# A change to a kernel

A Trainium2 kernel in raw Bass. Each change is traced through the code before it is run; then its result is given, and at the end why.

## The inputs

From the reference program:

~~~python
D_MODEL = 1024
BATCH = 1
SEQ = 256
DEPTH = 2
MEM_LEN = 256
HEAD_DIM = 64
EPS = 1e-6
A_WIDTH = D_MODEL // 2
A_HEADS = A_WIDTH // HEAD_DIM
MOBA_BLOCK = 256
MOBA_TOPK = 3
MOBA_QCHUNK = 64
B_HEADS = 4
B_VW = D_MODEL // 4
B_DV = B_VW // B_HEADS
B_DK = B_DV // 2
B_KW = B_HEADS * B_DK
GATE_RANK = 16
GATE_TEMP = 16.0
GLA_CHUNK = 64
M_WIDTH = D_MODEL // 4
M_HEADS = 4
M_DH = M_WIDTH // M_HEADS
IN_SPLITS = (A_WIDTH, A_WIDTH, A_WIDTH, A_WIDTH,
             B_KW, B_KW, B_VW, B_VW, GATE_RANK,
             M_WIDTH, M_WIDTH)
IN_PROJ = sum(IN_SPLITS)
DEPTH_2 = 1
HG_HEADS = 8
HG_KDIM = 128
HG_VDIM = 128
HG_CHUNK = 64
HG_WIDTH_K = HG_HEADS * HG_KDIM
HG_WIDTH_V = HG_HEADS * HG_VDIM
MLA_HEADS = 8
MLA_Q_RANK = 384
MLA_KV_RANK = 256
MLA_NOPE = 128
MLA_ROPE = 64
MLA_VDIM = 128
MLA_QK_DIM = MLA_NOPE + MLA_ROPE
ROPE_THETA = 10000.0
Q_BLOCK = 128
N_BRANCH = 2
IN_COLS = sum(IN_SPLITS_2)
N_GROUPS = 8
EXPERTS_PER_GROUP = 8
TOP_K_IN_GROUP = 2
EXPERT_FF = 512
def setup_inputs(seed=0):
    out = dict(first_inputs(seed))
    for name, value in second_inputs(seed + 1).items():
        if name != "x":
            out[name + "_2"] = value
    return out
def setup_inputs(seed=0):
    import zlib
    import numpy as np
    out = dict(_drawn_inputs(seed))
    spreads = {}
    factors = {'g_pre': 4.266,
     'g_q_moba': 3.509,
     'g_k_moba': 7.122,
     'g_gla_out': 5.162,
     'g_mem': 8.0,
     'g_q_mem': 8.0,
     'g_k_mem': 7.326,
     'attn_norm_w_2': 3.013,
     'hg_out_norm_w_2': 21.8,
     'mla_q_norm_w_2': 8.0,
     'mla_kv_norm_w_2': 8.0,
     'router_group_b_2': 32.232,
     'router_expert_b_2': 46.352,
     'final_norm_w_2': 8.084,
     'hg_lower_bound_2': 4.0,
     'ffn_norm_w_2': 8.0,
     'router_group_w_2': 4.666,
     'router_expert_w_2': 4.92,
     'expert_w1_2': 4.604,
     'expert_w3_2': 4.298,
     'expert_w2_2': 4.328}
    for name, (base, spread) in spreads.items():
        noise = np.random.default_rng([zlib.crc32(name.encode()), seed]).standard_normal(out[name].shape)
        drawn = base * np.exp(spread * noise) if base else spread * noise
        out[name] = __import__('jax').numpy.asarray(drawn.astype(out[name].dtype))
    for name, factor in factors.items():
        out[name] = (out[name] * factor).astype(out[name].dtype)
    return out
~~~

## The kernel

This version passes the check below. Parts that the changes do not touch are left out, as marked.

~~~python
from collections import deque
from contextlib import ExitStack, nullcontext
import concourse.bass as bass
from concourse import mybir
F32 = mybir.dt.float32
I32 = mybir.dt.int32
F32R = mybir.dt.float32r
ALU = mybir.AluOpType
ACTF = mybir.ActivationFunctionType
AXX = mybir.AxisListType.X
D = 1024
NE = 64
# ... lines 13 to 26 left out
for _n, _w in [("U", 512), ("UX", 256), ("MB", 128), ("Dm", 384), ("CM", 384), ("HM", 4), ("invf", 32),
               ("ident", 128), ("Lt", 128), ("ones", 128), ("places", 32), ("seats", 32), ("tie", 64), ("S4", 32), ("eps", 1), ("one", 1)]:
    CS[_n] = (_at, _at + _w)
    _at += _w
NCS, MIXERS = _at, CS["ident"][0]
EXP_LN = "natural_log_exp_and_others"
SILU = "silu_and_others"
SIGMOID = "sigmoid_and_others"
TABLES = {ACTF.Exp: EXP_LN, ACTF.Ln: EXP_LN, ACTF.Silu: SILU, ACTF.Sin: SILU, ACTF.Sigmoid: SIGMOID}
# ... lines 36 to 42 stand in the diff
NRW = 6
GROUPS = ((0, 512), (2, 256), (3, 256))
def regions():
    for lev, blk in LEV:
        for a in range(0, 128, blk):
            yield lev, a, a + blk // 2, blk // 2
# ... lines 49 to 56 left out
    def mark(self, sem, *names):
        n = self.count[sem.name] = self.count.get(sem.name, 0) + 1
        self.newest = (sem, n)
        for k in names:
            if self.dry:
                assert k not in self.value, k
                self.value[k] = (sem, n)
            else:
                assert self.value[k] == (sem, n), k
        return sem
# ... lines 67 to 70 left out
    def at(self, *name):
        return (None, 0) if self.dry else self.value[name]
# ... lines 73 to 79 left out
    def wait_ge(self, sem, value):
        if sem is not None and self.met.get(sem.name, 0) < value:
            self.met[sem.name] = value
            self.e.wait_ge(sem, value)
class Nothing:
    def then_inc(self, sem, by):
        return self
# ... lines 87 to 96 left out
    def __init__(self, pool, only=None):
        self.pool, self.only, self.value = pool, only, None
# ... lines 99 to 104 left out
class Job:
    def __init__(self, engine, length, step, after, behind, takes, gives, spare, table, rank, n):
        self.engine, self.length, self.step, self.takes, self.gives = engine, length, step, takes, gives
        self.spare, self.table, self.rank, self.n = spare, table, rank, n
        self.after, self.behind, self.then, self.follow, self.left = after, behind, [], [], 0
        self.started = self.ended = None
class Plan:
    BEHIND = {"PE": 200, "ACT": 140, "DVE": 115, "SP": 3000}
    def __init__(self):
        self.jobs, self.order = [], {"PE": [], "ACT": [], "DVE": [], "SP": []}
        self.free = {"bank": deque((b, 0) for b in range(8)), "sq": deque(("sq", i, 0) for i in range(2)),
# ... lines 116 to 152 left out
    def run(self):
# ... lines 154 to 160 left out
        busy, table = dict.fromkeys(self.order, 0), [None]
# ... lines 162 to 208 left out
def streams(A):
    def rows(w):
# ... lines 211 to 235 left out
def order_of_work(uses):
    P = Plan()
    P.pieces, P.ends, P.final, P.scores = [], {}, {}, {}
    parts = []
    for u, (kind, _, k, n, _) in enumerate(uses):
# ... lines 241 to 250 left out
    done, hi, lo, used, cursor = {}, [], [], [], [0]
    def pe(length, *step, **more):
        return P.job("PE", length, *step, **more)
    def act(length, *step, **more):
        return P.job("ACT", length, *step, **more)
    def dve(length, *step, **more):
        return P.job("DVE", length, *step, **more)
    def a(n):
        return 55 + 0.84 * n
    def v(n):
        return 60 + 1.07 * n
# ... lines 262 to 265 left out
    TURN, TINY, TINY_ACT, GAP = 109, 195, 240, 60
    def bank(only=None):
        return Place("bank", only)
# ... lines 269 to 312 left out
    def piece(lhs, k, jobs, first, final, after=(), takes=(), spare=0):
# ... lines 314 to 320 left out
        P.final[lhs] = p
        return used[-1]
    def mult(lhs, jobs, ready):
        bs = banks(1 + max(j[3] for j in jobs))
        at = [(t, c0, n, bs[b], o) for t, c0, n, b, o in jobs]
        for k in range(8):
            one = piece(lhs, k, at, k == 0, k == 7, after=[done["T", ready, k // 2 * 2]], takes=bs if k == 0 else (), spare=1)
        return bs, one
    def turn(n, k2, *after, hi=()):
        B = bank()
# ... lines 331 to 338 left out
    def stats(n, *after):
        G = Place("row")
        after = {0: [load("x"), loads["x1"]], "mem": [load("mem")]}.get(n, []) + list(after)
# ... lines 342 to 344 left out
        done["rstd", n] = dve(5 * TINY, "stats end", n, after=[three], gives=[G])
    def heads(l, what, bs, final):
        n = 256 if what in ("qm", "mk") else 512
        rows = "mem" if what == "mk" else l
        sq, nt = [Place("sq"), Place("sq")], [Place("nt"), Place("nt")]
        more = 2 * a(256) if n == 256 else 0
        one = act(more + 2 * a(n), "heads sq", l, what, bs, sq, after=[final, done["rstd", rows] if more else None], takes=sq,
                  table=SILU if what == "qm" else None)
        G = Place("heads")
        two = dve(2 * v(n) + 2 * TINY, "heads sum", l, what, sq, after=[one, done["rstd", rows]], takes=[G], gives=sq)
        three = act(2 * TINY_ACT, "heads root", l, what, after=[two], table=EXP_LN)
        four = dve(4 * TINY + 2 * v(n), "heads norm", l, what, bs, nt, after=[three], takes=nt, gives=[G, *bs])
        for t in range(2):
            B = bank()
            five = pe(n // 128 * TURN + GAP, "turn k", l, what, t, nt[t], B, after=[four], takes=[B], gives=[nt[t]])
            done[what, l, t] = act(a(n), "turn k", l, what, t, nt[t], B, after=[five], gives=[B])
        return one
    def attention(at, n, after):
        kind = at[0]
# ... lines 364 to 366 left out
        for i in range(n):
            if i % 2 == 0:
                pair = banks(2)
                scores = pe({"mem": 4 * 216, "moba": 2 * 330, "mla": 2 * 650 + 660}[kind] + GAP, "score pair", at, i, *pair,
# ... lines 371 to 373 left out
            if kind == "mem":
                one = dve(v(512), "scores", at, i, B, after=[scores])
                two = act(2 * a(256) + 300, "exp", at, i, after=[one, turned[i - nP] if i >= nP else None], gives=[B],
                          table=EXP_LN)
            else:
                one = dve(v(384) + v(128) + v(256), "scores", at, i, B, after=[scores, exps[i - 2] if i >= 2 else None],
                          gives=[B])
                two = act(a(128) + a(256) + 350, "exp", at, i, after=[one, turned[i - nP] if i >= nP else None], table=EXP_LN)
            exps.append(two)
            C = bank()
            three = pe(wide // 128 * TURN + GAP, "turn p", at, i, C, after=[two], takes=[C])
            turned.append(three)
            four = act(a(wide), "turn p", at, i, C, after=[three, valued[i - 2] if i >= 2 else None], gives=[C])
            O = bank()
            five = pe((4 if kind == "mem" else 3) * 220 + GAP, "values", at, i, O, after=[four, *after(-1)], takes=[O])
# ... lines 389 to 391 left out
    def gla(l):
        kept = []
        for t in range(2):
            DX, B, E, K, P0, P1, O = bank(), bank(), Place("E"), Place("K"), bank(), bank(), bank()
            Q = [Place("Q") for _ in range(4)]
            sq, G = Place("sq"), Place("gla")
            one = pe(2 * r(512) + 2 * r(128) + GAP, "gla decay", l, t, DX, B, after=[done["lf", l], done["kb", l], done["matrices"], *kept], takes=[DX, B], spare=1)
            two = act(a(512) + 2 * a(128), "gla exp", l, t, DX, B, E, after=[one, done.get(("kx", l))], takes=[E], gives=[B, DX],
                      table=EXP_LN)
            three = dve(3 * v(512) + v(128 if t == 0 else 512), "gla scale", l, t, E, K, Q,
                        after=[two, done["kb", l]], takes=[K, Q[0], Q[1]])
            done["kx" if t == 0 else "qx", l] = three
            four = pe(f(512) + 250 + GAP, "gla near", l, t, P0, P1, E, K, Q, after=[three], takes=[P0, P1], gives=[Q[0], Q[1]],
# ... lines 405 to 412 left out
            else:
                CX = bank()
                nine = pe(f(512) + GAP, "gla cross", l, CX, after=[three], takes=[CX])
                more = [act(a(512), "gla cross", l, CX, after=[nine], gives=[CX])]
            ten = pe((4 if t == 0 else 8) * 200 + GAP, "gla out", l, t, O, after=[eight, done["vb", l], *more], takes=[O])
            eleven = act(a(256), "gla sq", l, t, O, sq, after=[ten], takes=[sq])
            twelve = dve(v(256) + TINY, "gla sum", l, t, sq, after=[eleven], takes=[G], gives=[sq])
            thirteen = act(2 * TINY_ACT, "gla root", l, t, after=[twelve], table=EXP_LN)
            done["ob", l, t] = dve(4 * TINY + 2 * v(256), "gla norm", l, t, O, after=[thirteen, done["gb", l], done["rstd", "mem"]],
                                   gives=[O, G])
# ... lines 423 to 433 stand in the diff
                three = act(3 * 430, "decay log", l, sq, after=[two], table=EXP_LN)
                done["lf", l] = dve(3 * v(256), "decay end", l, sq, after=[three], gives=sq)
            elif q == "qkv":
                bs, final = mult(("h", l), [(None, 0, 128, 0, 0), (None, 128, 128, 0, 256), (0, 256, 256, 1, 0),
                                            (1, 256, 256, 1, 256)], l)
                done["vb", l] = act(2 * a(256), "qkv out", l, bs, after=[final, done["rstd", l]], gives=[bs[1]])
                done["kb", l] = dve(v(256) + v(1024), "qkv out", l, bs, after=[final], gives=[bs[0]])
# ... lines 441 to 447 left out
            elif q in ("q", "k", "qm"):
                bs, final = mult(("h", l), PAIR, l)
                first = heads(l, q, bs, final)
                if q == "qm":
                    if l == 0:
                        i = dve(4 * TINY, "sine", 1, after=[P.turns])
                        done["rope"] = act(a(64), "sine", 1, after=[i, first], table=SILU)
                    def there(i, l=l):
                        return [done["qm", l, t] for t in range(2)] + [done["mk", l, t] for t in range(2)] + done["moba", l]
                    done["mem att", l] = attention(("mem", l), 4, there)
                    turn(("o", l), 6, *done["mem att", l])
            elif q in ("ga", "va"):
                bs, final = mult(("h", l), PAIR, l)
                done[q, l] = act(2 * a(512) + (200 if q == "ga" else 0), q + " out", l, bs, after=[final, done["rstd", l]], gives=bs,
                                 table=SILU if q == "ga" else None)
                if l == 0 and q == "ga":
                    i = dve(4 * TINY, "sine", 0, after=[P.turns])
                    i = act(a(64), "sine", 0, after=[i, done["ga", 0]], table=SILU)
# ... lines 466 to 480 left out
        for k0 in (0, 2):
            one = dve(v(512), "gate a", l, k0, after=[done["ga", l], *done["moba", l][2 * k0:2 * k0 + 4]])
            turn(("o", l), k0, one)
        bs = [banks(2) for _ in range(2)]
# ... lines 485 to 501 left out
    two = act(a(1024), "bounds", after=[one], table=SIGMOID)
    bounds = dve(v(1024), "bounds end", after=[two])
    mixers = len(P.jobs)
    def group(half):
        bs, final = mult(("h", 2), PAIR, 2)
        sq, nt = [Place("sq"), Place("sq")], [Place("nt"), Place("nt")]
        one = act(2 * a(580), "f out", half, bs, sq, after=[final, done["rstd", 2]], takes=sq, gives=bs, table=SIGMOID)
        for t in range(2):
            done["fg", half, t] = two = dve(3 * v(512), "forget", half, t, sq[t], nt[t], after=[one, bounds], takes=[nt[t]])
            three = act(2 * a(512), "forget log", half, t, sq[t], after=[two], table=EXP_LN)
# ... lines 512 to 515 left out
        bs, final = mult(("h", 2), PAIR, 2)
        done["v", half] = act(2 * a(512), "i out", half, bs, after=[final, done["rstd", 2]], gives=bs)
        bs, final = mult(("h", 2), [(None, i * 128, 128, i // 2, i % 2 * 256) for i in range(4)], 2)
# ... lines 519 to 521 left out
        bs, final = mult(("h", 2), [(0, 0, n, 0, 0), (1, 0, n, 1, 0)], 2)
# ... lines 523 to 537 left out
    def up_projections():
        rows = [done["fg", g, t] for g in range(2) for t in range(2)]
# ... lines 540 to 606 left out
    B = bank()
# ... lines 608 to 617 left out
    before = P.jobs[mixers:]
    barrier = [P.job(e, 0, "end", "mixers", after=before, rank=9) for e in ("PE", "ACT", "DVE")]
    for half in range(2):
        bs, final = mult(("h", 2), PAIR, 2)
# ... lines 622 to 626 left out
    for name in ("sa", "sb"):
        for half in range(2):
            bs, final = mult(("h", 2), PAIR, 2)
            done[name, half] = act(2 * a(580), "gate out", name, half, bs, after=[final, *barrier], gives=bs, table=SIGMOID)
    h_free = used[-1]
    for half in range(2):
        bs, final = mult(("oa",), PAIR, "oa")
        done["ya", half] = dve(2 * v(512), "branch a", half, bs, after=[final, done["sa", half], *barrier], gives=bs)
    table = act(1, "table", after=[done["sb", 1]], table=EXP_LN)
# ... lines 636 to 643 left out
        bs, final = mult(("om",), PAIR, "om")
# ... lines 645 to 651 left out
        bs, final = mult(("y",), jobs, "y")
# ... lines 653 to 659 left out
    P.logits = bank(5)
    logits = []
    def late(c, k0, n):
        B = [bank() for _ in range(2 if c == 3 else n // 2)]
        one = pe(2 * n * TURN + GAP, "turn x", c, k0, n, B, after=[done["new x", 2, c], used[P.final["om",]]], takes=B)
# ... lines 665 to 669 left out
        logits.append(pe(4 * n * 111 + GAP, "logits", k0, n, P.logits, after=two, takes=[P.logits] if k0 == 0 else [],
# ... lines 671 to 681 left out
    act(2 * TINY_ACT, "mean x", after=[P.jobs[-1]], table=EXP_LN, rank=1)
    parts_x(3, 256)
    before = list(P.jobs)
# ... lines 685 to 687 left out
    P.run()
# ... lines 689 to 691 left out
def program(nc, A, out, cap=CAP):
    with ExitStack() as ctx:
# ... lines 694 to 703 left out
        def mem(kb, cols):
            a = int(kb * 256)
            return arena[:, a:a + cols]
        banks = [ctx.enter_context(nc.psum_tensor(f"ps{i}", [128, 512], F32)) for i in range(8)]
        def ps(B):
            return banks[B[0]]
# ... lines 710 to 722 left out
        pk = mem(136 + MIXERS / 256, NPK)
        late = mem(136 + (MIXERS + NPK) / 256, NCS - MIXERS)
        small = mem(148, 256)
        assert MIXERS + PK["gffn"][0] >= 2048 and NCS + NPK <= 10.75 * 256
        sqb = [mem(196 + 2 * i, 512) for i in range(2)]
        ntb = [mem(201 + 2 * i, 512) for i in range(2)]
# ... lines 729 to 734 stand in the diff
        spread, diag = mem(181, 256), mem(182, 256).rearrange("p (t c) -> p t c", t=2)
        memx = mem(72, 2048).rearrange("p (t d) -> p t d", t=2)
        mTr = rounded("mT_hi", 64, 8, 256), rounded("mT_lo", 96, 8, 256)
        mkT_ = [mem(a, 512).rearrange("p (j s) -> p j s", j=2) for a in (72, 64)]
        mv_ = [mem(a, 512).rearrange("p (t c) -> p t c", t=2) for a in (74, 66)]
        ga = mem(76, 1024).rearrange("p (t c) -> p t c", t=2)
        kbT = mem(80, 256)
        wgu = mem(81, 256)
        rbT = mem(82, 256)
        lfr = rounded("lfb_hi", 83, 2, 128), rounded("lfb_lo", 82, 2, 128)
        vb = mem(84, 512).rearrange("p (t c) -> p t c", t=2)
        gb = mem(86, 512).rearrange("p (t c) -> p t c", t=2)
# ... lines 747 to 805 left out
        SS = {n: sm(2) for n in (0, "mem", 1, 2, "cq", "ckv")}
        EV = {n: sm(2) for n in (0, "mem", 1, 2)}
        R2 = {n: sm(2) for n in (0, "mem", 1, 2)}
        SS["qm"], SS["mk"], SS["q"], SS["k"] = sm(8), sm(8), sm(16), sm(16)
# ... lines 810 to 826 left out
        ident = c("ident")
        assert CS["U"] == (0, 512) and CS["UX"] == (512, 768)
        UU = rounded("U_hi", 136, 1, 768)
        s_cst, s_mem, s_id, s_pk = sem("s_cst"), sem("s_ml"), sem("s_id"), sem("s_pk")
# ... lines 831 to 836 left out
        pe_mult, pe_turn, pe_full, pe_prob, pe_lin = (sem(n) for n in ("pe_mult", "pe_turn", "pe_full", "pe_prob", "pe_lin"))
        pe_moe, pe_x = sem("pe_moe"), sem("pe_x")
        act_hi, act_turned, act_out, act_norm, act_prob, act_lin = (
            sem(n) for n in ("act_hi", "act_turned", "act_out", "act_norm", "act_prob", "act_lin"))
        act_moe = sem("act_moe")
        dve_lo, dve_turned, dve_out, dve_norm, dve_prob, dve_lin = (
            sem(n) for n in ("dve_lo", "dve_turned", "dve_out", "dve_norm", "dve_prob", "dve_lin"))
# ... lines 844 to 850 left out
        mark, at, ever = book.mark, book.at, book.ever
# ... lines 852 to 931 left out
        HEADWISE = {"qm": (4, 256), "mk": (4, 256), "q": (8, 512), "k": (8, 512)}
# ... lines 933 to 946 left out
        def tensor(e):
            w = Waits(e)
            def room(B):
                b, n = B
                w.wait_ge(*ever("outA", b, n - 1))
                w.wait_ge(*ever("outV", b, n - 1))
            def turns(B, src, n, names):
                for j in range(n):
                    i = e.transpose(ps(B)[:, j * 128:j * 128 + 128], src[:, j * 128:j * 128 + 128], ident)
                i.then_inc(mark(pe_turn, ("in", *B), *names), 1)
            for kind, *s in plan.order["PE"]:
                if kind == "mult":
# ... lines 959 to 963 left out
                    for j, (t, c0, n, B, o) in enumerate(jobs):
                        if first and o == 0:
                            room(B)
# ... lines 967 to 978 left out
                elif kind == "turn":
                    n, k2, B = s
                    src = turned(n, k2)[0]
                    w.wait_ge(s_id, 16)
# ... lines 983 to 998 left out
                        w.wait_ge(*at("fin", ("mem", n[1]), 3))
                    else:
                        w.wait_ge(*at("gated", n[1], k2))
                    room(B)
                    for k in range(2):
                        for t in range(2):
# ... lines 1005 to 1010 stand in the diff
                    w.wait_ge(s_gu[l], 16)
                    room(B)
                    for t in range(2):
                        i = e.matmul(ps(B)[:, t * 128:t * 128 + 128], rbT[0:16, t * 128:t * 128 + 128],
                                     wgu[0:16, l * 128:l * 128 + 128], start=True, stop=True)
                    i.then_inc(mark(pe_full, ("in", *B)), 1)
                elif kind == "turn k":
                    l, what, t, nt, B = s
                    w.wait_ge(*at("normed", what, l, t))
                    room(B)
                    turns(B, ntb[nt[1]], HEADWISE[what][1] // 128, [("F", *nt)])
                elif kind == "score pair":
                    a, i, *bs = s
                    j = i // 2
                    rows = slice(0, 64), slice(64, 128)
                    if a[0] == "mem":
                        for what in ("qm", "mk"):
                            w.wait_ge(*at("qkT", what, a[1], 0))
                            w.wait_ge(*at("qkT", what, a[1], 1))
                        room(bs[0])
                        room(bs[1])
                        for t in range(2):
                            for r, B in zip(rows, bs):
# ... lines 1034 to 1037 left out
                    elif a[0] == "moba":
# ... lines 1039 to 1041 left out
                        room(bs[0])
                        room(bs[1])
                        for r, B in zip(rows, bs):
                            e.matmul(ps(B)[:, 0:128], qT[r, j, 0:128], kT1[r, j, 0:128], start=True, stop=True)
                        for r, B in zip(rows, bs):
                            e.matmul(ps(B)[:, 128:384], qT[r, j, 128:256], kT1[r, j, 0:256], start=True, stop=True).then_inc(
                                mark(pe_prob, ("in", *B)), 1)
                    else:
# ... lines 1050 to 1055 left out
                        for h, B in zip((i, i + 1), bs):
                            room(B)
# ... lines 1058 to 1061 left out
                        for r, B in zip(rows, bs):
                            e.matmul(ps(B)[:, 0:128], qpT[r, j, 0:128], kpT[r, 0:128], start=False, stop=True,
                                     skip_group_check=True)
                        for r, B in zip(rows, bs):
                            e.matmul(ps(B)[:, 128:384], qpT[r, j, 128:256], kpT[r, 0:256], start=False, stop=True,
                                     skip_group_check=True).then_inc(mark(pe_prob, ("in", *B)), 1)
                elif kind == "turn p":
# ... lines 1069 to 1071 left out
                    room(B)
                    turns(B, P, P.shape[1] // 128, [("pt", a, i)])
                elif kind == "values":
# ... lines 1075 to 1080 left out
                    room(B)
# ... lines 1082 to 1265 left out
                elif kind == "turn x":
# ... lines 1267 to 1270 left out
                    for t in range(2):
                        w.wait_ge(*at("new x", 2, c_, t))
                        for k in range(n):
# ... lines 1274 to 1276 left out
                            if t and k % each == each - 1:
                                i.then_inc(mark(pe_turn, ("in", *B)), 1)
# ... lines 1279 to 1403 left out
            for ex in range(NE - 1):
# ... lines 1405 to 1411 left out
                if ex == 9:
                    w.wait_ge(*at("mxr"))
                    w.wait_ge(*at("hid", ex - 1))
                    e.transpose(B6[0:1, 0:128], mxr, ident).then_inc(mark(pe_moe, ("worst",)), 1)
# ... lines 1416 to 1486 left out
        def scalar(e):
            w = Waits(e)
            table = [None]
            def use(want):
                if want != table[0]:
                    table[0] = want
                    e.preload_act_table_set(want)
            def run(o, i, f, scale=1.0, **more):
                if f in TABLES:
                    use(TABLES[f])
                return e.activation(o, i, f, scale=scale, **more)
            def copy(o, i, scale=1.0):
                return e.activation(o, i, ACTF.Copy, scale=scale)
# ... lines 1500 to 1502 left out
            def root(what, width, *key):
# ... lines 1504 to 1506 left out
                run(r0, ms, ACTF.Ln).then_inc(mark(act_norm), 1)
                w.wait_ge(*book.newest)
                run(r0, r0, ACTF.Exp, scale=-0.5).then_inc(mark(act_norm, ("r0", *key)), 1)
            def squared(B, sq, heads, dim, *key):
# ... lines 1511 to 1516 left out
                run(o, i, ACTF.Square).then_inc(mark(act_norm, ("squared", *key)), 1)
            use(EXP_LN)
            for kind, *s in plan.order["ACT"]:
                if kind == "stats sum":
                    n, = s
                    if n in (0, "mem"):
                        for arrived in (s_x if n == 0 else [s_mem]):
                            w.wait_ge(arrived, 16)
                        run(oG[:, 0, :], (x if n == 0 else memx)[:, 0, :], ACTF.Square, accum_out=SS[n][:, 0:1]).then_inc(
# ... lines 1526 to 1528 left out
                elif kind == "turn":
# ... lines 1530 to 1542 left out
                    else:
                        copy(hi[:, 0, :], i[:, 0, :], scale=gain[:, 0:1])
                        o = copy(hi[:, 1, :], i[:, 1, :], scale=gain[:, 1:2])
                    o.then_inc(mark(act_turned, ("Thi", n, k2)), 1)
                elif kind == "split":
# ... lines 1548 to 1560 left out
                    (hi, _), src = parts_of(q), columns(u, kp, half, n)
                    if uses[u][0] == "fold":
                        hi = in_runs(hi, n // 128)
                    o = copy(hi, src, scale=p(gain)[:, kp:kp + 1] if gain else 1.0)
                    o.then_inc(mark(act_hi, ("hi", q)), 1)
                elif kind == "gb out":
# ... lines 1567 to 1576 stand in the diff
                    use(EXP_LN)
                    w.wait_ge(s_cst, 48)
                    w.wait_ge(*at("z", l))
                    w.wait_ge(*ever("F", *sq[1][0:2], sq[1][2] - 1))
                    run(az, z, ACTF.Abs).then_inc(mark(act_norm), 1)
                    w.wait_ge(*book.newest)
                    run(az, az, ACTF.Exp, scale=-1.0).then_inc(mark(act_norm), 1)
                    w.wait_ge(*book.newest)
                    run(az, az, ACTF.Ln, bias=c("one")).then_inc(mark(act_norm, ("az", l)), 1)
                elif kind == "qkv out":
# ... lines 1587 to 1589 left out
                    for t in range(2):
                        o = copy(vb[:, t, :], ps(bs[1])[:, t * 256:t * 256 + 256], scale=R2[l][:, t:t + 1])
                    o.then_inc(mark(act_out, ("vb", l), ("outA", *bs[1])), 1)
                elif kind == "heads sq":
                    l, what, bs, sq = s
                    heads, n = HEADWISE[what]
                    if what == "mk":
                        w.wait_ge(*at("rstd", "row", "mem"))
                        for t in range(2):
                            w.wait_ge(*at("in", *bs[t]))
                            copy(mv_[l][:, t, :], ps(bs[t])[:, 256:512], scale=SS["mem"][:, t:t + 1]).then_inc(
                                mark(act_out, ("V", "mem", l, t)), 1)
                    if what == "qm":
                        use(SILU)
                        w.wait_ge(*at("rstd", "row", l))
                        for t in range(2):
                            w.wait_ge(*at("in", *bs[t]))
                            run(gm[:, t, :], ps(bs[t])[:, 256:512], ACTF.Silu, scale=SS[l][:, t:t + 1]).then_inc(
                                mark(act_out, ("gm", l, t)), 1)
                    for t in range(2):
                        squared(bs[t], sq[t], heads, 64, what, l, t)
                        book.also("outA", *bs[t])
# ... lines 1612 to 1614 left out
                elif kind == "ga out":
                    l, bs = s
                    use(SILU)
                    for t in range(2):
                        w.wait_ge(*at("in", *bs[t]))
                        run(ga[:, t, :], ps(bs[t])[:, :], ACTF.Silu, scale=SS[l][:, t:t + 1]).then_inc(
                            mark(act_out, ("ga", l, t), ("outA", *bs[t])), 1)
                elif kind == "va out":
                    l, bs = s
                    w.wait_ge(*at("rstd", "row", l))
                    for t in range(2):
                        w.wait_ge(*at("in", *bs[t]))
                        copy(va[:, t, :], ps(bs[t])[:, :], scale=SS[l][:, t:t + 1]).then_inc(
                            mark(act_out, ("V", "moba", l, t), ("outA", *bs[t])), 1)
                elif kind == "turn k":
                    l, what, t, nt, B = s
                    dst, gain = {"qm": (qmT, f"gqm{l}"), "mk": (mkT_[l], f"gkm{l}"), "q": (qT, f"gqa{l}"),
# ... lines 1632 to 1635 left out
                    copy(dst[:, :, t * 128:t * 128 + 128], ps(B)[:, 0:n * 128].rearrange("p (j s) -> p j s", j=n),
                         scale=g8[what, l] if (what, l) in g8 else p(gain)).then_inc(mark(act_turned, ("qkT", what, l, t), ("outA", *B)), 1)
                elif kind == "exp":
# ... lines 1639 to 1651 left out
                    src = ps(B) if a[0] == "mem" else place(a, i, "S")[0]
                    for j, (t, c0, m) in enumerate(SEGS[a[0]]):
                        o = run(P[:, c0:c0 + m], src[:, c0:c0 + m], ACTF.Exp, bias=nm[:, j:j + 1], accum_out=su[:, j:j + 1])
                    o.then_inc(mark(act_prob, ("exp", a, i), *([("outA", *B)] if a[0] == "mem" else [])), 1)
                elif kind == "turn p":
# ... lines 1657 to 1661 left out
                    copy(T, ps(B)[:, 0:T.shape[1]]).then_inc(mark(act_prob, ("pc", a, i), ("outA", *B)), 1)
                elif kind in ("gla exp", "hg exp"):
                    if kind == "gla exp":
                        l, t, DX, B, E = s
                        scale = 1.0 / 16.0
                    else:
                        g, t, h4, B, E = s
                        scale = 1.0
# ... lines 1670 to 1674 left out
                    run(o[:, 512:640], ps(B)[:, 0:128], ACTF.Exp, scale=-scale).then_inc(
                        mark(act_lin, ("e", *E), ("outA", *B)), 1)
                    if kind == "gla exp":
# ... lines 1678 to 1680 left out
                        run(EXb, ps(DX)[:, 0:128], ACTF.Exp, scale=scale).then_inc(
                            mark(act_lin, ("ex", l, t), ("outA", *DX)), 1)
                elif kind == "hg ex":
# ... lines 1684 to 1690 left out
                    run(scr[3], ps(DX)[:, :], ACTF.Exp).then_inc(mark(act_lin, ("ex2", g, t), ("outA", *DX)), 1)
                elif kind in ("gla collect", "hg collect"):
# ... lines 1693 to 1701 left out
                    o.then_inc(mark(act_lin, far, ("outA", *P1)), 1)
                elif kind == "gla cross":
                    l, CX = s
                    w.wait_ge(*at("in", *CX))
                    copy(attb[2], ps(CX)[:, :]).then_inc(mark(act_lin, ("ax", l), ("outA", *CX)), 1)
                elif kind == "hg cross":
# ... lines 1708 to 1710 left out
                    copy(scr[2], ps(CX)[:, :]).then_inc(mark(act_lin, ("ax2", g), ("outA", *CX)), 1)
# ... lines 1712 to 1723 left out
                elif kind == "sine":
# ... lines 1725 to 1727 left out
                    run((sinT, cosT)[i], rt[:, 128:192], ACTF.Sin).then_inc(mark(act_out, ("rope", i)), 1)
# ... lines 1729 to 1741 left out
                elif kind == "turn x":
                    k, B = s
                    w.wait_ge(*at("in", *B))
                    copy(hT[:, k, :], ps(B)[:, 0:256], scale=p("gffn")[:, k:k + 1]).then_inc(
# ... lines 1746 to 1748 left out
                elif kind == "bounds":
                    w.wait_ge(*at("lb", "gap"))
                    run(lb[:, 0, :], lb[:, 0, :], ACTF.Sigmoid).then_inc(mark(act_out, ("lb", 0)), 1)
                elif kind == "f out":
                    half, bs, sq = s
                    use(SIGMOID)
                    w.wait_ge(*at("rstd", "row", 2))
                    for t in range(2):
# ... lines 1757 to 1759 left out
                        run(sqb[sq[t][1]], ps(bs[t])[:, :], ACTF.Sigmoid, scale=SS[2][:, t:t + 1]).then_inc(
                            mark(act_out, ("f", half, t), ("outA", *bs[t])), 1)
                elif kind == "forget log":
# ... lines 1763 to 1765 left out
                    run(sqb[sq[1]], sqb[sq[1]], ACTF.Ln).then_inc(mark(act_out), 1)
                    w.wait_ge(*book.newest)
                    copy(logs(half, t, slice(0, 512))[0], sqb[sq[1]]).then_inc(mark(act_out, ("lf2 hi", half, t)), 1)
                elif kind == "spread":
                    B, = s
                    w.wait_ge(*at("in", *B))
                    copy(spread, ps(B)[:, 0:256]).then_inc(mark(act_out, ("spread",), ("outA", *B)), 1)
# ... lines 1773 to 1778 left out
                elif kind == "i out":
                    half, bs = s
                    w.wait_ge(*at("r2", 2))
                    for t in range(2):
                        w.wait_ge(*at("in", *bs[t]))
                        copy(v[:, t, half * 512:half * 512 + 512], ps(bs[t])[:, :], scale=R2[2][:, t:t + 1]).then_inc(
                            mark(act_out, ("v", half, t), ("outA", *bs[t])), 1)
                elif kind == "hq silu":
# ... lines 1787 to 1792 left out
                    i.then_inc(mark(act_out, ("hq", half)), 1)
                elif kind == "c sq":
                    what, bs, sq = s
                    n = 384 if what == "cq" else 256
                    for t in range(2):
# ... lines 1798 to 1800 left out
                        run(sqb[sq[t][1]][:, 0:n], ps(bs[t])[:, 0:n], ACTF.Square, accum_out=SS[what][:, t:t + 1]).then_inc(
# ... lines 1802 to 1810 left out
                elif kind == "qn":
# ... lines 1812 to 1815 left out
                    copy(qnT[:, half * 4 + h:half * 4 + h + 2, :].rearrange("p h s -> p (h s)"), ps(B)[:, :],
                         scale=192.0 ** -0.5).then_inc(mark(act_out, ("qn", half * 4 + h), ("outA", *B)), 1)
                elif kind == "turn qp":
                    half, t, nt, B = s
                    w.wait_ge(*at("in", *B))
                    copy(qpT[:, half * 2:half * 2 + 2, t * 128:t * 128 + 128],
                         ps(B)[:, 0:256].rearrange("p (j s) -> p j s", j=2), scale=192.0 ** -0.5).then_inc(
# ... lines 1823 to 1835 left out
                elif kind == "hg gate":
                    half, bs, sq = s
                    use(SILU)
                    for t in range(2):
                        w.wait_ge(*ever("F", *sq[t][0:2], sq[t][2] - 1))
                        w.wait_ge(*at("in", *bs[t]))
                        run(sqb[sq[t][1]], ps(bs[t])[:, :], ACTF.Silu, scale=SS[2][:, t:t + 1]).then_inc(
                            mark(act_out, ("hg silu", half, t), ("outA", *bs[t])), 1)
                elif kind == "gate out":
# ... lines 1845 to 1847 left out
                    for t in range(2):
                        w.wait_ge(*at("in", *bs[t]))
                        run((sa if name == "sa" else sb_)[:, t, half * 512:half * 512 + 512], ps(bs[t])[:, :],
                            ACTF.Sigmoid, scale=SS[2][:, t:t + 1]).then_inc(mark(act_out, (name, t, half), ("outA", *bs[t])), 1)
# ... lines 1852 to 1855 left out
            w.wait_ge(*at("rstd", "row", 3))
# ... lines 1857 to 1862 left out
            run(gx, gx, ACTF.Exp).then_inc(mark(act_moe, ("gx exp",)), 1)
            w.wait_ge(*at("es"))
            run(es, es, ACTF.Exp).then_inc(mark(act_moe, ("es exp",)), 1)
# ... lines 1866 to 1869 left out
            for ex in range(NE):
# ... lines 1871 to 1878 left out
                run(sil[ex % 2], B6[:, 0:128], ACTF.Silu).then_inc(mark(act_moe, ("sil", ex)), 1)
# ... lines 1880 to 1889 left out
            def end_root(t):
                ms, r0 = (o[:, t:t + 1] for o in guess["late"])
                w.wait_ge(*at("ms", "end", t))
                run(r0, ms, ACTF.Ln).then_inc(mark(act_norm), 1)
                w.wait_ge(*book.newest)
                run(r0, r0, ACTF.Exp, scale=-0.5).then_inc(mark(act_norm, ("r0", "end", t)), 1)
# ... lines 1896 to 1901 left out
            for t in range(2):
                w.wait_ge(*at("rstd", "end", t))
                w.wait_ge(*at("weighed", t))
                copy(done_[:, t, 0:512], weighed[:, t, :], scale=SS["end"][:, t:t + 1]).then_inc(mark(act_out, ("out", t, 0)), 1)
            w.wait_ge(*at("flag"))
            over = e.value_load(flagi[0:1, 0:1])
            with e.If(over > 0):
                w.wait_ge(*at("out", 1, 1))
                e.preload_act_table_set(SILU)
                for n in range(2 * NE):
# ... lines 1912 to 1915 left out
                    e.activation(H1s, B4[:, :], ACTF.Silu, scale=SS[3][:, n % 2:n % 2 + 1]).then_inc(fa_silu, 1)
                e.preload_act_table_set(EXP_LN)
                w.wait_ge(fv_sum, 4 * NE)
                for t in range(2):
                    e.activation(mem(188 + 4 * t, 1024), x[:, t, :], ACTF.Square, accum_out=SS["end"][:, t:t + 1]).then_inc(fa_norm, 1)
                ms, r0 = guess["late"]
                w.wait_ge(fv_norm, 1)
                e.activation(r0, ms, ACTF.Ln).then_inc(fa_norm, 1)
                w.wait_ge(fa_norm, 3)
                e.activation(r0, r0, ACTF.Exp, scale=-0.5).then_inc(fa_norm, 1)
            e.end_ifs()
        def vector(e):
            w = Waits(e)
            def copy(o, i):
                return e.tensor_copy(o, i)
# ... lines 1931 to 1954 left out
            def rsqrt(what, ss, *key):
# ... lines 1956 to 1963 left out
                tt(ss, ss, r0, ALU.mult).then_inc(mark(dve_norm, ("rstd", *key)), 1)
# ... lines 1965 to 2001 left out
            for kind, *s in plan.order["DVE"]:
# ... lines 2003 to 2033 left out
                elif kind == "turn":
# ... lines 2035 to 2044 left out
                    o.then_inc(mark(dve_turned, ("T", n, k2), ("outV", *B)), 1)
                elif kind == "split":
                    q, = s
                    u, kp, n, part = plan.pieces[q]
                    hi, lo = parts_of(q)
                    w.wait_ge(*at("hi", q))
                    src, gain = columns(u, kp, part, n), uses[u][4]
                    if uses[u][0] == "fold":
                        o = tt(in_runs(lo, n // 128), src, in_runs(hi.bitcast(F32), n // 128), ALU.subtract)
                    elif gain:
                        o = stt(lo, src, p(gain)[:, kp:kp + 1], hi.bitcast(F32), ALU.mult, ALU.subtract)
# ... lines 2056 to 2065 stand in the diff
                    w.wait_ge(*at("in", *B))
                    for q in sq:
                        w.wait_ge(*ever("F", *q[0:2], q[2] - 1))
                    w.wait_ge(*at("rstd", "row", l))
                    for t in range(2):
                        o = stt(z[:, t * 128:t * 128 + 128], ps(B)[:, t * 128:t * 128 + 128], SS[l][:, t:t + 1], p(f"bz{l}"),
                                ALU.mult, ALU.add)
                    o.then_inc(mark(dve_out, ("z", l), ("outV", *B)), 1)
# ... lines 2074 to 2084 left out
                elif kind == "qkv out":
# ... lines 2086 to 2089 left out
                    stt(qh, bc(ps(bs[0])[:, 0:256], 1, 4), 32.0 ** -0.5, bc(c("HM"), 2, 256), ALU.mult, ALU.mult).then_inc(
                        mark(dve_out, ("qb", l), ("outV", *bs[0])), 1)
                elif kind == "heads sum":
                    l, what, sq = s
                    n, rows = HEADWISE[what][0], "mem" if what == "mk" else l
# ... lines 2095 to 2097 left out
                    w.wait_ge(*at("ev", rows))
                    mean("heads", ss, 64, what, l, eps=EV[rows])
                elif kind == "heads norm":
# ... lines 2101 to 2104 left out
                    for t in range(2):
                        w.wait_ge(*at("outA", *bs[t]))
                        w.wait_ge(*ever("F", *nt[t][0:2], nt[t][2] - 1))
                        tt(heads_of(ntb[nt[t][1]][:, 0:width], n), heads_of(ps(bs[t])[:, 0:width], n),
                           bc(ss[:, t * n:t * n + n], 2, 64), ALU.mult).then_inc(
                            mark(dve_norm, ("normed", what, l, t), ("outV", *bs[t])), 1)
                elif kind == "scores":
# ... lines 2112 to 2122 left out
                    if a[0] != "mem":
# ... lines 2124 to 2130 left out
                        o.then_inc(mark(dve_prob, ("outV", *B)), 1)
                        w.wait_ge(*book.newest)
                    if a[0] == "mem":
                        total(nm, src[:, :].rearrange("p (t m) -> p t m", t=2), ALU.max, negate=True).then_inc(
                            mark(dve_prob, ("mx", a, i), ("outV", *B)), 1)
# ... lines 2136 to 2139 left out
                elif kind == "values":
# ... lines 2141 to 2156 left out
                    o.then_inc(mark(dve_prob, ("fin", a, i), ("outV", *B)), 1)
                elif kind == "gate a":
                    l, k0 = s
                    cs = slice(k0 * 128, k0 * 128 + 256)
                    w.wait_ge(*at("ga", l, 0))
                    w.wait_ge(*at("ga", l, 1))
                    w.wait_ge(*at("fin", ("moba", l), 2 * k0 + 3))
                    tt(oG[:, :, cs], oG[:, :, cs], ga[:, :, cs], ALU.mult).then_inc(mark(dve_prob, ("gated", l, k0)), 1)
# ... lines 2165 to 2200 left out
                elif kind in ("gla collect", "hg collect"):
# ... lines 2202 to 2206 left out
                    tt(att.rearrange("p (h i) -> p h i", h=4), ps(P0)[:, :].rearrange("p (h i) -> p h i", h=4),
                       bc(c("MB"), 1, 4), ALU.mult).then_inc(mark(dve_lin, near, ("outV", *P0)), 1)
# ... lines 2209 to 2212 left out
                elif kind == "gla norm":
# ... lines 2214 to 2216 left out
                    w.wait_ge(*at("outA", *O))
# ... lines 2218 to 2220 left out
                    w.wait_ge(*at("gb", l))
                    tt(o, o, gb[:, t, :], ALU.mult).then_inc(mark(dve_lin, ("ob", l, t)), 1)
# ... lines 2223 to 2226 left out
                elif kind == "hg norm":
# ... lines 2228 to 2230 left out
                    w.wait_ge(*at("outA", *O))
                    tt(heads_of(oG[:, t, g * 512:g * 512 + 512], 4), heads_of(ps(O)[:, :], 4), bc(ss, 2, 128),
                       ALU.mult).then_inc(mark(dve_lin, ("og", g, t), ("outV", *O)), 1)
# ... lines 2234 to 2303 left out
                elif kind == "turn x":
                    k0, n, B = s
                    w.wait_ge(*at("in", *B))
                    tt(hT[:, k0:k0 + n, :], ps(B)[:, 0:256 * n].rearrange("p (k s) -> p k s", k=n), bc(p("gffn")[:, k0:k0 + n], 2, 256),
                       ALU.mult).then_inc(mark(dve_turned, *[("T", 3, k0 + k) for k in range(n)], ("outV", *B)), 1)
# ... lines 2309 to 2347 left out
                elif kind == "spread":
                    w.wait_ge(*at("rstd", "row", 2))
# ... lines 2350 to 2366 left out
                elif kind == "c norm":
# ... lines 2368 to 2370 left out
                    for t in range(2):
                        w.wait_ge(*at("outA", *bs[t]))
# ... lines 2373 to 2379 left out
                            rotate(heads_of(ps(bs[t])[:, 256:320], 1), heads_of(kr[:, 0:64], 1), 1, t, ("outV", *bs[t]),
                                   factor=SS[2][:, t:t + 1])
                            w.wait_ge(*book.newest)
                            copy(kr[:, 64:128], kr[:, 0:64]).then_inc(mark(dve_out, ("nckv", t)), 1)
                elif kind == "turn cq":
                    t, nt, B = s
                    w.wait_ge(*at("in", *B))
                    tt(cqT[:, :, t * 128:t * 128 + 128], ps(B)[:, 0:384].rearrange("p (k s) -> p k s", k=3),
                       bc(p("gcq"), 2, 128), ALU.mult).then_inc(mark(dve_turned, ("cq", t), ("outV", *B)), 1)
                elif kind == "turn ckv":
                    t, nt, B = s
                    w.wait_ge(*at("in", *B))
                    tt(ckvT[:, :, t * 128:t * 128 + 128], ps(B)[:, 0:256].rearrange("p (k s) -> p k s", k=2),
                       bc(p("gckv"), 2, 128), ALU.mult).then_inc(mark(dve_turned, ("ckv", t), ("outV", *B)), 1)
# ... lines 2394 to 2415 left out
                elif kind == "branch b":
                    half, bs = s
                    cs = slice(half * 512, half * 512 + 512)
                    for t in range(2):
                        w.wait_ge(*at("in", *bs[t]))
                        w.wait_ge(*at("sb", t, half))
                        tt(sb_[:, t, cs], sb_[:, t, cs], ps(bs[t])[:, :], ALU.mult).then_inc(mark(dve_out, ("outV", *bs[t])), 1)
# ... lines 2423 to 2435 left out
            stt(SS[3], SS[3], 1.5, r0, ALU.add, ALU.mult).then_inc(mark(dve_norm, ("rstd", "row", 3)), 1)
# ... lines 2437 to 2587 left out
            def end_rsqrt(t):
# ... lines 2589 to 2595 left out
                tt(ss, ss, r0, ALU.mult).then_inc(mark(dve_norm, ("rstd", "end", t)), 1)
# ... lines 2597 to 2653 left out
        def sync(e):
# ... lines 2655 to 2688 left out
            e.dma_start(late[:, 0:128], A["cst"][:, MIXERS:MIXERS + 128]).then_inc(s_id, 16)
# ... lines 2690 to 2747 left out
        for engine in (tensor, scalar, vector, sync):
# ... lines 2749 to 2834 left out
~~~

## The check

Each version is built for the chip and then run in the instruction-level simulator with its race detector on. The run must end, and the outputs must be finite and agree with the reference within bounds. A version can fail by a data race, a semaphore race, a deadlock, NaN or inf, wrong values, a read of memory that it has not written, or a refusal by the build. The simulator fills memory that was never written with NaN and refuses most reads of bytes that still belong to an earlier tile. The race detector takes semaphore waits and drains, with what follows from them, as order. Queue order serves between TensorE's matmuls and transposes, except in the row-tile case below; on another engine it does not order a compute instruction's write after an earlier compute instruction's read, whatever the distance. It also counts as data races, when nothing orders them, two engines on one PSUM bank and 32-partition quadrant, reads included; two matmuls from different row tiles of one tiling mode into one bank and quadrant; and two Pool instructions in which different Q7 cores both read or both write the same 16 partitions, the cores being counted from each operand's start partition. A wait on an engine's compute instruction covers its earlier compute instructions. Most reads of SBUF or PSUM bytes last written under another tensor's name are refused, padding included.

## Change 1, to the kernel above

~~~diff
--- before.py
+++ after.py
@@ -36,7 +36,7 @@
 LEV = [(1, 32), (2, 64), (3, 128)]
 ORDER = (("gb", "qkv", "mem0", "mem1", "q", "k", "va", "ga", "qm"),
          ("gb", "qkv", "q", "k", "va", "ga", "qm"))
-COLS = {"gb": (2560, 2944), "qkv": (2048, 2560), "qm": (2832, 3344), "ga": (1536, 2048),
+COLS = {"gb": (2560, 2832), "qkv": (2048, 2560), "qm": (2832, 3344), "ga": (1536, 2048),
         "q": (0, 512), "k": (512, 1024), "va": (1024, 1536)}
 PLANES = (0, 1, 2, 3, 4, 5, 6, 7)
 BY_TURN = ((4, 5), (0, 1), (2, 3), (6, 7))
@@ -423,11 +423,14 @@
     def layer(l):
         for q in ORDER[l]:
             if q == "gb":
-                bs, final = mult(("h", l), [(0, 0, 256, 0, 0), (1, 0, 256, 0, 256), (None, 256, 128, 1, 0)], l)
+                bs, final = mult(("h", l), [(0, 0, 272, 0, 0), (1, 0, 272, 1, 0)], l)
                 if l == 0:
                     stats(0, used[2])
-                done["gb", l] = act(2 * a(256), "gb out", l, bs, after=[final, done["rstd", l]], gives=[bs[0]], table=SILU)
-                rb = dve(v(256), "gb out", l, bs, after=[final], gives=[bs[1]])
+                rb = dve(2 * v(16), "rb out", l, bs, after=[final])
+                done["gb", l] = act(2 * a(256), "gb out", l, bs, after=[final, rb, done["rstd", l]], gives=bs, table=SILU)
+                B = bank()
+                rb = pe(2 * 70 + GAP, "turn rb", l, B, after=[rb], takes=[B])
+                rb = dve(v(256), "turn rb", l, B, after=[rb], gives=[B])
                 B, sq = bank(), [Place("sq"), Place("sq")]
                 one = pe(4 * 160, "decay", l, B, sq, after=[rb], takes=[B, *sq])
                 two = dve(2 * v(128), "decay", l, B, sq, after=[one, done["rstd", l]], gives=[B])
@@ -729,6 +732,7 @@
         scr = [mem(184 + 2 * i, 512) for i in range(6)]
         asm = mem(205.25, 32)
         squares = mem(205.5, 6)
+        rbs = mem(205.625, 32).rearrange("p (t c) -> p t c", t=2)
         rope = mem(200, 256)
         cosT, sinT = rope[:, 0:64], rope[:, 64:128]
         rt = mem(149, 256)
@@ -1005,6 +1009,14 @@
                             i = e.transpose(ps(B)[:, k * 256 + t * 128:k * 256 + t * 128 + 128],
                                             src[:, t, (k2 + k) * 128:(k2 + k) * 128 + 128], ident)
                     i.then_inc(mark(pe_turn, ("in", *B)), 1)
+                elif kind == "turn rb":
+                    l, B = s
+                    w.wait_ge(s_id, 16)
+                    w.wait_ge(*at("rb rows", l))
+                    room(B)
+                    for t in range(2):
+                        i = e.transpose(ps(B)[0:16, t * 128:t * 128 + 128], rbs[:, t, :], ident)
+                    i.then_inc(mark(pe_turn, ("in", *B)), 1)
                 elif kind == "decay":
                     l, B, _ = s
                     w.wait_ge(*at("rb", l))
@@ -1567,10 +1579,10 @@
                     l, bs = s
                     use(SILU)
                     w.wait_ge(*at("rstd", "row", l))
-                    w.wait_ge(*at("in", *bs[0]))
-                    for t in range(2):
-                        o = run(gb[:, t, :], ps(bs[0])[:, t * 256:t * 256 + 256], ACTF.Silu, scale=SS[l][:, t:t + 1])
-                    o.then_inc(mark(act_out, ("gb", l), ("outA", *bs[0])), 1)
+                    for t in range(2):
+                        w.wait_ge(*at("in", *bs[t]))
+                        o = run(gb[:, t, :], ps(bs[t])[:, 0:256], ACTF.Silu, scale=SS[l][:, t:t + 1])
+                    o.then_inc(mark(act_out, ("gb", l), ("outA", *bs[0]), ("outA", *bs[1])), 1)
                 elif kind == "decay log":
                     l, sq = s
                     z, az = sqb[sq[0][1]][:, 0:256], sqb[sq[1][1]][:, 0:256]
@@ -2056,10 +2068,16 @@
                     else:
                         o = tt(lo, src, hi.bitcast(F32), ALU.subtract)
                     o.then_inc(mark(dve_lo, ("lo", q)), 1)
-                elif kind == "gb out":
+                elif kind == "rb out":
                     l, bs = s
-                    w.wait_ge(*at("in", *bs[1]))
-                    copy(rbT[0:16, :], ps(bs[1])[0:16, 0:256]).then_inc(mark(dve_out, ("rb", l), ("outV", *bs[1])), 1)
+                    for t in range(2):
+                        w.wait_ge(*at("in", *bs[t]))
+                        o = copy(rbs[:, t, :], ps(bs[t])[:, 256:272])
+                    o.then_inc(mark(dve_out, ("rb rows", l), ("outV", *bs[0]), ("outV", *bs[1])), 1)
+                elif kind == "turn rb":
+                    l, B = s
+                    w.wait_ge(*at("in", *B))
+                    copy(rbT[0:16, :], ps(B)[0:16, 0:256]).then_inc(mark(dve_out, ("rb", l), ("outV", *B)), 1)
                 elif kind == "decay":
                     l, B, sq = s
                     z = sqb[sq[0][1]][:, 0:256]
~~~

### Trace

1. The diff, hunk by hunk.
- `COLS["gb"]` goes from (2560, 2944) to (2560, 2832): 272 columns instead of 384.
- Plan, `q == "gb"`: `mult` jobs become two of 272 columns, t=0 into `bs[0]`, t=1 into `bs[1]`, both at o=0. New DVE job "rb out"; ACT "gb out" now comes after it and gives both banks; new PE and DVE jobs "turn rb" on a fresh bank `B`.
- New SBUF view `rbs = mem(205.625, 32)`, shape [128, 2, 16].
- PE "turn rb": waits on `s_id` and "rb rows", `room(B)`, two transposes, mark on `pe_turn`.
- ACT "gb out": reads `ps(bs[t])[:, 0:256]`, marks "outA" for both banks.
- DVE "rb out": reads `ps(bs[t])[:, 256:272]` into `rbs`, marks "rb rows" and "outV" for both banks. DVE "turn rb": copies `ps(B)[0:16, 0:256]` into `rbT`, marks "rb".

2. Columns. IN_SPLITS gives 4×512 = 2048, then 128+128 = 2304, then 256 to 2560. The gate takes 2560 to 2816 and the rank-16 part 2816 to 2832. The new range is 256 gate columns plus 16 rank columns, so local columns 256:272 are the rank part. `"qm"` starts at 2832, which agrees. A 272-column fp32 output is 1088 bytes, inside one 2 KiB bank. `banks(1 + max(j[3]))` yields 2 banks. In the PE code `if first and o == 0: room(B)` fires for both jobs, since both have o=0. How `streams` and `piece` cut a 272-wide weight is in lines left out.

3. Placement of `rbs`. `a = int(205.625 * 256)` = 52640, so columns 52640 to 52672. `squares = mem(205.5, 6)` covers 52608 to 52614. `asm` covers 52544 to 52576. `ntb[1]` ends at 205×256 = 52480. No printed buffer overlaps. The end lies at byte 210688, or 205.75 KiB. The arena's size is in lines left out. First writer is DVE "rb out"; first reader is PE "turn rb", after `at("rb rows", l)`, so the read follows its write under the same name.

4. DVE "rb out", run by hand for l=0. Trip t=0: `w.wait_ge(*at("in", *bs[0]))`, then a copy of `ps(bs[0])[:, 256:272]`, 128 partitions, all four quadrants, into `rbs[:, 0, :]`. Trip t=1: the same for `bs[1]`. Only the last copy increments `dve_out`; a wait on it covers the earlier one. For l=1, does the rewrite of `rbs` race with layer 0's transposes? DVE "turn rb" of l=0 waits on `("in", *B)`, which the last transpose increments, and it stands earlier on the DVE queue. The transposes' reads are therefore over before the rewrite issues.

5. PE "turn rb". `rbs[:, t, :]` is [128, 16] fp32 in SBUF, the output `ps(B)[0:16, t*128:t*128+128]` is [16, 128], and `ident` is 128×128. For t=0 columns 0:128 are written, for t=1 columns 128:256. Nothing accumulates, and both come from TensorE in one row position. DVE then reads exactly `[0:16, 0:256]`, every element written, after `at("in", *B)`. Values: `rbT[r, t*128 + s]` is the unscaled rank part for token t*128+s, and "decay" applies `SS[l]` afterwards as before. Shapes and contents fit.

6. Freeing of `B`. DVE marks `("outV", *B)`, and the next PE user's `room` waits on `ever("outA")` and `ever("outV")` of the previous use. For `bs[0]` and `bs[1]` both "outA" and "outV" are now marked, so the next matmul into either bank waits for both readers. The write-after-read against TensorE is closed by `room`.

7. Readers of `bs[0]` and `bs[1]`. Before the change each bank had a single reader: ACT read `bs[0]` and DVE read `bs[1]`. After it each bank has two: DVE reads columns 256:272 and ACT reads columns 0:256, both over partitions 0 to 127. Are these two reads ordered? The check counts two engines on one bank and quadrant as a race, reads included. The Trainium skill, "PSUM — Partial Sum Buffer", states that a ScalarE read with a VectorE read on one bank and quadrant collides, even at disjoint columns.

8. The waits of ACT "gb out": `use(SILU)`, `w.wait_ge(*at("rstd", "row", l))`, and `w.wait_ge(*at("in", *bs[t]))`. None names "rb rows" or `("outV", *bs[t])`. DVE "rb out" waits only on "in". Other steps that share a bank carry such a line, for instance `w.wait_ge(*at("outA", *bs[t]))` in "heads norm". The plan's `after=[final, rb, done["rstd", l]]` sets the order of jobs in the lists; the printed emitters write each `wait_ge` by hand, so it yields no semaphore wait.

9. Could the "rstd" wait close it by chance? It is a wait on `dve_norm`, incremented in `rsqrt` by DVE "stats end". A wait on a DVE instruction covers earlier DVE instructions, so it closes the race only if "rb out" precedes "stats end" on the DVE queue. For l=0, `stats(0, used[2])` is ready after piece k=2, while "rb out" comes after `final`, piece k=7. The statistics chain is a few short jobs, plus a sum over x. The expected order puts "stats end" first; `P.run` is left out. For l=1 the statistics of the new x depend only on x, while "rb out" needs the turns and all eight pieces. There too "stats end" most likely stands first.

10. Could an earlier ACT instruction carry a wait on later DVE work? ACT neighbours are "split" jobs of "qkv" pieces, which write `hi` ahead of DVE's `lo`, as `w.wait_ge(*at("hi", q))` shows. Their own waits, in lines left out, could reach a DVE split through reuse of a part slot. The plan puts "gb out" shortly behind "rb out", so such a wait would have to reach "rb out" or DVE work issued after it, directly or through another engine, and fall into that short gap, in both layers. The printed lines show no such wait. Both engines are released by the same "in" increments of PE, so the ACT Silu on `bs[0]` and the DVE copy from `bs[0]` stand unordered.

11. Deadlock. "turn rb" takes one more bank while `bs` is still held, out of 8. PE waits on "rb rows", which needs only "in" from earlier PE work. DVE "turn rb" waits on PE "turn rb". The chain runs forward with no cycle. Each new name is marked once per layer, which satisfies `assert k not in self.value`.

12. Weighing. Shapes, placement, values and the write-after-read cases close. The open fault is the pair of reads of `bs[0]` and `bs[1]` by ScalarE and VectorE, met in layer 0's first projection, ahead of any output comparison. A refusal over the 272-wide stream is possible but rests on omitted lines. An accidental order through "rstd" is the remaining way to a pass. The forecast is a PSUM bank conflict reported as a data race between ACT "gb out" and DVE "rb out".

Verdict before the run: it fails with a data race (chance of passing: 13 in 100).

### Result

The version failed with a data race.

~~~text
PsumBankConflict: PSUM bank conflict (core 0): Activation READ(ps2) and the earlier DVE READ(ps2) both use PSUM bank 2, partitions 0-31, and nothing orders them: the earlier instruction is DVE instruction #338 and engine Activation is only synchronized with DVE instructions through #333.
Prior Instruction I-15105 : DVE TensorCopy wait:S[pe_mult]>=107 out=[dt.float32@arena_set+52640:[[52736, 128], [1, 16]]] in=[dt.float32@ps2_set+256:[[512, 128], [1, 16]]] 
Current Instruction I-12410 : ACT Activation wait:S[dve_norm]>=80 out=[dt.float32@arena_set+22016:[[52736, 128], [1, 256]]] in=[dt.float32@ps2_set:[[512, 128], [1, 256]], 0, dt.float32@arena_set+37892:[[52736, 128], [1, 1]], 0] func=ActivationFunctionType.Silu 
~~~

## Trying a fix

Step 8 found it. The ScalarE Silu into `gb` (column 22016) waits on `dve_norm`, which covers DVE through #333; the copy into `rbs` (column 52640) from bank 2 is #338. "gb out" needs a wait on "rb rows", whose increment covers both copies.

~~~diff
--- before.py
+++ after.py
@@ -1580,4 +1580,5 @@
                     use(SILU)
                     w.wait_ge(*at("rstd", "row", l))
+                    w.wait_ge(*at("rb rows", l))
                     for t in range(2):
                         w.wait_ge(*at("in", *bs[t]))
~~~

Both Silu reads now follow both DVE copies in each layer, so neither bank is read by two engines at once. The plan already puts "gb out" after "rb out", and that copy needs only PE's increments, so the wait should close no cycle. What remains is a fault hidden behind this one: an omitted buffer over `rbs`, or omitted code that does not handle 272 columns. Both look unlikely, so a pass is expected. Chance of passing: 87 in 100.

The patched version passed the check.

The patched version passes, so the wait on "rb rows" cures the reported fault, and it orders the same pair of reads in both layers. The 272-column stream and the place of `rbs` pass as well; nothing ran on a chip. One overlap is given up: the Silu on `bs[0]` can no longer start before the copy from `bs[1]` is done. The forecast's doubts about an omitted buffer and omitted code were guesses at left-out lines, and neither came true.

## Why change 1 failed

The rule is the check's: two engines on one PSUM bank and quadrant need an order, reads included. The Trainium skill, "PSUM — Partial Sum Buffer", agrees: such reads collide even at disjoint columns and can return wrong data. On a chip the reads can go wrong whenever they overlap (not run). Before the change ACT read only `bs[0]` and DVE only `bs[1]`, so the two never met on a bank.

The trace in hindsight. Steps 7 and 8 decided it. Step 9 rested on the left-out `P.run`; the message settles it for the reported pair, since ACT's waits, "rstd" among them, reach only #333 and the copy is #338. Step 10 rested on left-out ACT waits; none reached the reported copy. The doubts of steps 2 and 3, the 272-wide stream and the arena size, are settled by the patched version's pass and the message: rows hold 52736 columns and `rbs` ends at 52672. Step 12's "layer 0's first projection" is not borne out: the message prints no layer, but the Silu's scale at `arena_set+37892` lies four columns past the start of `small` (148 × 256 = 37888), which fits `SS[1]`, and `dve_norm>=80` and `pe_mult>=107` look too high for the first projection. The reported pair is most likely layer 1's. The same pair of layer 0 comes earlier and drew no report. If the reported pair is layer 1's, some wait of ACT must already have ordered the layer 0 pair, through "rstd" or a left-out line. Step 9's expected order for l=0 is then not shown, and the claim of step 10 that the reads stand unordered does not hold for layer 0.

To carry over. When a change in raw Bass lets two engines use one PSUM bank and 32-partition quadrant, even at different columns and even if both only read, find the wait that orders the later access after the earlier one. It may name the earlier access's own mark, or one that follows from it, such as the mark of a later compute instruction of the same engine. An ordering edge in a planning list is not a semaphore wait.
